# A change to a kernel

A Trainium2 kernel in Tile for eight cores. Each change is traced through the code before it is run; then its result is given, and at the end why.

## The inputs

From the reference program:

~~~python
D_MODEL = 1024
BATCH = 1
SEQ = 2048
DEPTH = 1
HEAD_DIM = 64
CONV_WIDTH = D_MODEL // 2
CONV_GROUPS = CONV_WIDTH // HEAD_DIM
CONV_K = 3
LRU_WIDTH = D_MODEL
LRU_HEADS = LRU_WIDTH // HEAD_DIM
LRU_CONV_K = 4
LRU_C = 8.0
MIX_WIDTH = CONV_WIDTH + LRU_WIDTH
IN_COLS = 3 * CONV_WIDTH + 2 * LRU_WIDTH
D_FF = 4 * D_MODEL
EPS = 1e-6
kernel_name = "hymba_style_shortconv_rglru_block"
_drawn_inputs = setup_float32
def setup_float32(seed: int = 0) -> dict:
    key = jax.random.key(0)
    ks = jax.random.split(key, 20)
    L = DEPTH
    nrm = jax.random.normal
    x = nrm(ks[0], (BATCH, SEQ, D_MODEL), jnp.float32)
    norm_mix_g = 1.0 + 0.02 * nrm(ks[1], (L, D_MODEL), jnp.float32)
    w_in = nrm(ks[2], (L, D_MODEL, IN_COLS), jnp.float32) * D_MODEL ** -0.5
    conv_w = nrm(ks[3], (L, CONV_K, CONV_WIDTH), jnp.float32) * CONV_K ** -0.5
    rnn_conv_w = nrm(ks[4], (L, LRU_CONV_K, LRU_WIDTH), jnp.float32) * LRU_CONV_K ** -0.5
    rnn_conv_b = 0.01 * nrm(ks[5], (L, LRU_WIDTH), jnp.float32)
    w_a = nrm(ks[6], (L, LRU_HEADS, HEAD_DIM, HEAD_DIM), jnp.float32) * HEAD_DIM ** -0.5
    b_a = 0.01 * nrm(ks[7], (L, LRU_WIDTH), jnp.float32)
    w_x = nrm(ks[8], (L, LRU_HEADS, HEAD_DIM, HEAD_DIM), jnp.float32) * HEAD_DIM ** -0.5
    b_x = 0.01 * nrm(ks[9], (L, LRU_WIDTH), jnp.float32)
    a_c = jax.random.uniform(ks[10], (L, LRU_WIDTH), jnp.float32, 0.9, 0.999)
    s = a_c ** (1.0 / LRU_C)
    lru_lambda = jnp.log(s) - jnp.log1p(-s)
    g_norm_conv = 1.0 + 0.02 * nrm(ks[11], (L, CONV_WIDTH), jnp.float32)
    g_norm_rnn = 1.0 + 0.02 * nrm(ks[12], (L, LRU_WIDTH), jnp.float32)
    w_out = nrm(ks[13], (L, MIX_WIDTH, D_MODEL), jnp.float32) * MIX_WIDTH ** -0.5
    norm_mlp_g = 1.0 + 0.02 * nrm(ks[14], (L, D_MODEL), jnp.float32)
    w_mlp_in = nrm(ks[15], (L, D_MODEL, D_FF), jnp.float32) * D_MODEL ** -0.5
    w_mlp_out = nrm(ks[16], (L, D_FF, D_MODEL), jnp.float32) * D_FF ** -0.5
    final_norm_g = 1.0 + 0.02 * nrm(ks[17], (D_MODEL,), jnp.float32)
    return {"x": x, "norm_mix_g": norm_mix_g, "w_in": w_in, "conv_w": conv_w,
            "rnn_conv_w": rnn_conv_w, "rnn_conv_b": rnn_conv_b,
            "w_a": w_a, "b_a": b_a, "w_x": w_x, "b_x": b_x,
            "lru_lambda": lru_lambda, "g_norm_conv": g_norm_conv,
            "g_norm_rnn": g_norm_rnn, "w_out": w_out, "norm_mlp_g": norm_mlp_g,
            "w_mlp_in": w_mlp_in, "w_mlp_out": w_mlp_out,
            "final_norm_g": final_norm_g}
def setup_float32(seed=0):
    import zlib
    import numpy as np
    out = dict(_drawn_inputs(seed))
    spreads = {}
    factors = {'b_a': 28.086,
     'b_x': 21.869,
     'g_norm_conv': 82.129,
     'g_norm_rnn': 62.939,
     'norm_mlp_g': 13.776,
     'final_norm_g': 23.358}
    for name, (base, spread) in spreads.items():
        noise = np.random.default_rng([zlib.crc32(name.encode()), seed]).standard_normal(out[name].shape)
        drawn = base * np.exp(spread * noise) if base else spread * noise
        out[name] = __import__('jax').numpy.asarray(drawn.astype(out[name].dtype))
    for name, factor in factors.items():
        out[name] = (out[name] * factor).astype(out[name].dtype)
    return out
def setup_inputs():
    return {k: jnp.asarray(v).astype(jnp.bfloat16) for k, v in setup_float32(0).items()}
~~~

## The kernel

This version passes the check below.

~~~python
from contextlib import ExitStack
import numpy as np
from concourse import bass, mybir
from concourse.libnrt import (
    PhysicalAddress,
    get_dma_mask_from_physical,
    logical_to_physical_core_id,
)
from concourse.masks import make_identity
F32 = mybir.dt.float32
BF16 = mybir.dt.bfloat16
ACT = mybir.ActivationFunctionType
ALU = mybir.AluOpType
AX = mybir.AxisListType
ENG = mybir.EngineType
D = 1024
T = 256
H = 4
EPS = 1e-6
ALL = [list(range(8))]
NC_A = 6
LNEXP = "natural_log_exp_and_others"
def input_shard_spec():
    return {}
def _core_table():
    t = np.zeros((8, 128, 65), np.float32)
    for core in range(8):
        t[core, :, 64] = float(core > 0)
        for c in range(core):
            for i in range(8):
                t[core, c * 8 + i, i * 8 + 8 - core + c] = 1.0
    return t
def _send_plan(arm):
    rank = arm.logical % 8
    first = arm.logical - rank
    phys = [logical_to_physical_core_id(first + r, arm.node_id_4 & 1, trn_type="TRN2") for r in range(8)]
    assert phys[rank] % 128 == arm.pa.phys % 128
    masks = [get_dma_mask_from_physical(p, phys[0]) for p in phys]
    return rank, phys[0], [[e for e in range(16) if m >> e & 1] for m in masks]
def kernel(tc, ins, outs):
    nc = tc.nc
    x = ins["x"][0]
    out = outs[0][0]
    w_in = ins["w_in"][0].rearrange("(k p) c -> p k c", p=128)
    w_out = ins["w_out"][0].rearrange("(k p) c -> p k c", p=128)
    w_m1 = ins["w_mlp_in"][0].rearrange("(k p) c -> p k c", p=128)
    w_m2 = ins["w_mlp_out"][0].rearrange("(k p) c -> p k c", p=128)
    table = nc.inline_tensor(_core_table(), name="core_table")
    with (
        tc.sbuf_pool(name="wts", bufs=20) as wpool,
        tc.sbuf_pool(name="const", bufs=1) as cpool,
        tc.sbuf_pool(name="work", bufs=2) as pool,
        tc.psum_pool(name="ps", bufs=8) as pp,
        tc.manual_schedule(engines={ENG.PE, ENG.Activation, ENG.DVE}),
    ):
        def bank(name):
            return pp.tile([128, 512], F32, tag="ps", name=name)
        nc.scalar.preload_act_table_set(LNEXP)
        pid = nc.sync.partition_id()
        big = cpool.tile([128, 32, T], BF16, tag="big", name="big")
        bx, gg, yg, ycn, yc = big[:, 0:8, :], big[:, 8:16, :], big[:, 16:24, :], big[:, 24:28, :], big[:, 28:32, :]
        warm = big[:, 28:30, :].rearrange("p a t -> p (a t)")
        nc.vector.memset(warm, 0.0)
        prms = [cpool.tile([128, 128], BF16, name=f"prm{i}") for i in range(4)]
        for t in prms:
            nc.vector.memset(t[:], 0.0)
        xh = pool.tile([H, D], BF16, tag="o1", bufs=1, name="xh")
        xhs = cpool.tile([128, D // 32], BF16, name="xhs")
        xt = cpool.tile([128, 2, D], BF16, name="xt")
        for b in range(2):
            nc.sync.dma_start(out=xt[:, b, :], in_=x[bass.ds(pid * T + b * 128, 128), :])
        row = {}
        def load_prm(eng, key, ap, g, r):
            n = ap.shape[0] * ap.shape[1] // 128
            eng.dma_start(out=prms[g][r:r + n, :], in_=ap.rearrange("a (k p) -> (a k) p", p=128))
            row[key] = g * 128 + r
            return r + n
        apid = nc.scalar.partition_id()
        halo = x[bass.ds((apid * T + 2048 - H) % 2048, H), :]
        nc.scalar.dma_start(out=xh[:, :], in_=halo)
        nc.scalar.dma_start(out=xhs[:, :], in_=halo.rearrange("h (s f) -> (h s) f", f=D // 32))
        identf = cpool.tile([128, 128], F32, name="identf")
        make_identity(nc, identf[:])
        load_prm(nc.gpsimd, "g_mix", ins["norm_mix_g"], 0, 0)
        bd = {}
        wi = {}
        def load_in(c, hh):
            w = wpool.tile([128, 8, 256], BF16, tag="w", name=f"wi{c}{hh}")
            nc.sync.dma_start(out=w[:], in_=w_in[:, :, c * 512 + hh * 256:c * 512 + (hh + 1) * 256])
            return w
        wi[3, 0] = load_in(3, 0)
        for key in ("w_a", "w_x"):
            bd[key] = cpool.tile([128, 8, 128], BF16, name="bd_" + key)
        r = 0
        for g, group in enumerate(((("rw", ins["rnn_conv_w"][0]), ("rb", ins["rnn_conv_b"])),
                                   (("lam", ins["lru_lambda"]), ("b_a", ins["b_a"]), ("b_x", ins["b_x"]), ("cw", ins["conv_w"][0])),
                                   (("g_nc", ins["g_norm_conv"]), ("g_nr", ins["g_norm_rnn"]), ("g_mlp", ins["norm_mlp_g"])))):
            r = 0
            for key, ap in group:
                r = load_prm(nc.gpsimd, key, ap, g + 1, r)
        for key in ("w_a", "w_x"):
            nc.vector.memset(bd[key][:], 0.0)
        def load_bd(key):
            src = ins[key][0].rearrange("(j two) i o -> two i j o", two=2)
            nc.sync.dma_start(out=bd[key][0:64, :, 0:64], in_=src[0])
            nc.sync.dma_start(out=bd[key][64:128, :, 64:128], in_=src[1])
        ctab = cpool.tile([128, 65], F32, name="ctab")
        nc.sync.dma_start(out=ctab[:, :], in_=table[bass.ds(pid, 1), :, :].rearrange("o p c -> (o p) c"))
        load_bd("w_a")
        wi[1, 0] = load_in(1, 0)
        load_bd("w_x")
        wi[3, 1] = load_in(3, 1)
        for c, hh in ((2, 0), (4, 0), (0, 0), (4, 1), (1, 1), (2, 1), (0, 1), (5, 0), (5, 1), (6, 0), (6, 1)):
            wi[c, hh] = load_in(c, hh)
        def load_rows(src, i, name):
            w = wpool.tile([128, 2, 1024], BF16, tag="w", name=name)
            nc.sync.dma_start(out=w[:], in_=src[:, 2 * i:2 * i + 2, :])
            return w
        wo = [load_rows(w_out, i, f"wo{i}") for i in range(6)]
        gfin = {}
        for parts, n in ((1, D), (2, 512), (4, 256)):
            gfin[parts] = cpool.tile([128, n], BF16, name=f"gfin{parts}")
            src = ins["final_norm_g"].rearrange("(h d) -> h d", h=parts)
            m = 128 // parts
            for h in range(parts):
                nc.sync.dma_start(out=gfin[parts][h * m:(h + 1) * m, :], in_=src[h:h + 1, :].broadcast_to([m, n]))
        held = {}
        w1 = []
        def load_w1(lo, hi):
            for i in range(lo, hi):
                w = wpool.tile([128, 8, 256], BF16, tag="w", name=f"w1_{i}")
                ld = nc.sync.dma_start(out=w[:], in_=w_m1[:, :, i * 256:(i + 1) * 256])
                if i == lo and lo:
                    tc.add_manual_dep(ld.ins, held["hin"].ins.name,
                                      mybir.DependencyInfo(mybir.DependencyClass.Sync, mybir.DependencyReason.DATA))
                w1.append(w)
        load_w1(0, 2)
        wps = bank("warm")
        def warm_up(n):
            for _ in range(n):
                nc.tensor.matmul(wps[:], lhsT=warm[:, 0:128], rhs=warm, start=True, stop=True)
        warm_up(8)
        ident = cpool.tile([128, 128], BF16, name="ident")
        nc.vector.tensor_copy(ident[:], identf[:])
        ones = cpool.tile([128, 128], BF16, name="ones")
        nc.vector.memset(ones[:], 1.0)
        epsc = cpool.tile([128, 1], F32, name="epsc")
        nc.vector.memset(epsc[:], EPS)
        ss = cpool.tile([128, 6], F32, name="ss")
        nc.vector.memset(ss[:], 0.0)
        onesf = cpool.tile([128, 128], F32, name="onesf")
        nc.vector.memset(onesf[:], 1.0)
        segs = cpool.tile([128, H], F32, name="segs")
        nc.vector.tensor_reduce(segs[:], identf[:].rearrange("a (h s) -> a h s", h=H), axis=AX.X, op=ALU.add)
        pps = pp.tile([128, 4, 128], BF16, tag="ps", name="pps")
        par = cpool.tile([128, 4, 128], F32, name="par")
        def to_cols(g):
            nc.tensor.transpose(pps[:, g, :], prms[g][:], ident[:])
            nc.vector.tensor_copy(par[:, g, 0:(8, 40, 36, 20)[g]], pps[:, g, 0:(8, 40, 36, 20)[g]])
        def col(key, j):
            return cols(key, j, 1)
        def cols(key, j, n):
            g, r = divmod(row[key] + j, 128)
            return par[:, g, r:r + n]
        xps = [pp.tile([128, 2, 512], BF16, tag="ps", name=f"xps{i}") for i in range(4)]
        def turn_rows(b):
            for d in range(8):
                nc.tensor.transpose(xps[d // 2][:, d % 2, H + b * 128:H + (b + 1) * 128], xt[:, b, d * 128:(d + 1) * 128], ident[:])
        turn_rows(0)
        every = [cpool.tile([64, 128], F32, name=f"every{b}") for b in range(2)]
        pay = cpool.tile([128, 2, 2, 4], F32, name="pay")
        junk = pool.tile([128, D], BF16, name="junk", bufs=1)
        junkv = pool.tile([128, D], BF16, tag="ob1", name="junkv", bufs=1)
        dss = cpool.tile([128, H + T], F32, name="dss")
        rsps = bank("rsps")
        def spread(c0, n, which, src):
            nc.vector.tensor_scalar_mul(dss[:, c0:c0 + n], src, ss[:, which:which + 1])
            nc.tensor.matmul(rsps[:, c0:c0 + n], lhsT=onesf[:], rhs=dss[:, c0:c0 + n], start=True, stop=True)
        def squares(b):
            nc.scalar.activation(junk[:, 0:512], xt[:, b, 0:512], ACT.Square, accum_out=ss[:, b:b + 1])
            nc.vector.scalar_tensor_tensor(junkv[:, 512:D], xt[:, b, 512:D], 1.0, xt[:, b, 512:D], ALU.mult, ALU.mult, accum_out=ss[:, 3 + b:4 + b])
            nc.vector.tensor_add(ss[:, b:b + 1], ss[:, b:b + 1], ss[:, 3 + b:4 + b])
        squares(0)
        to_cols(0)
        nc.vector.scalar_tensor_tensor(junkv[:, 0:D // 32], xhs[:], 1.0, xhs[:], ALU.mult, ALU.mult, accum_out=ss[:, 5:6])
        turn_rows(1)
        for d in range(8):
            nc.tensor.transpose(xps[d // 2][:, d % 2, 0:H], xh[:, d * 128:(d + 1) * 128], ident[0:H, 0:H])
        warm_up(2)
        squares(1)
        prs = [bank(f"xrps{i}") for i in range(2)]
        def first_two(k):
            for i in range(2):
                nc.tensor.matmul(prs[i][:, 0:H + T], lhsT=wi[3, 0][:, k, i * 128:(i + 1) * 128], rhs=xTg[:, k, :],
                                 start=(k == 0), stop=(k == 7))
        hT = cpool.tile([128, 8, H + T], BF16, tag="e4", name="hT")
        xTg = cpool.tile([128, 8, H + T], BF16, tag="c4", name="xTg")
        rsb = cpool.tile([128, H + T], F32, name="rsb")
        def turned(k):
            src = xps[k // 2][:, k % 2, 0:H + T]
            if k < 2:
                nc.scalar.activation(xTg[:, k, :], src, ACT.Copy, scale=col("g_mix", k))
            else:
                nc.vector.tensor_scalar_mul(xTg[:, k, :], src, col("g_mix", k))
        for k in range(2):
            turned(k)
            first_two(k)
        spread(0, H, 5, segs[:])
        spread(H, 128, 0, identf[:])
        spread(H + 128, 128, 1, identf[:])
        for k in range(2, 8):
            turned(k)
        nc.scalar.activation(rsb[:], rsps[:, 0:H + T], ACT.Ln, scale=1.0 / D, bias=epsc[:])
        nc.scalar.activation(rsb[:], rsb[:], ACT.Exp, scale=-0.5)
        nc.gpsimd.tensor_scalar_mul(rsb[:, 0:H], rsb[:, 0:H], ctab[:, 64:65])
        def normed(eng, k, n=1):
            eng.tensor_mul(hT[:, k:k + n, :], xTg[:, k:k + n, :], rsb[:].unsqueeze(1).broadcast_to([128, n, H + T]))
        for k in range(2, 8):
            if k == 4:
                to_cols(1)
            first_two(k)
        for k in (2, 4, 6):
            normed(nc.gpsimd, k, 2)
        normed(nc.vector, 0, 2)
        def taps(dst, raw, lo, cols, bias=None):
            n = len(cols)
            ts = []
            for k in range(n):
                t = pool.tile([128, T], BF16, tag=f"tap{k}", name=f"tap{k}")
                ts.append(t)
                if k == n - 1 and bias is not None:
                    nc.vector.tensor_scalar(t[:], raw[:, lo + k:lo + k + T], cols[k], bias, ALU.mult, ALU.add)
                else:
                    nc.vector.tensor_scalar_mul(t[:], raw[:, lo + k:lo + k + T], cols[k])
            if n == 4:
                nc.vector.tensor_add(ts[1][:], ts[0][:], ts[1][:])
                nc.vector.tensor_add(ts[3][:], ts[2][:], ts[3][:])
                nc.vector.tensor_add(dst, ts[1][:], ts[3][:])
            else:
                nc.vector.tensor_add(ts[1][:], ts[0][:], ts[1][:])
                nc.vector.tensor_add(dst, ts[1][:], ts[2][:])
        xr = cpool.tile([128, 8, T], BF16, tag="d4", name="xr")
        raws = {}
        def first_raw(j):
            raws[j] = pool.tile([128, H + T], BF16, tag="raw", bufs=3, name="raw")
            nc.vector.tensor_mul(raws[j][:], prs[j][:, 0:H + T], rsb[:])
        def taps_r(j):
            taps(xr[:, j, :], raws[j], 1, [col("rw", 8 * k + j) for k in range(4)], col("rb", j))
        first_raw(0)
        to_cols(2)
        sp4 = cpool.tile([128, 8], F32, name="sp4")
        nsp4 = cpool.tile([128, 8], F32, name="nsp4")
        hba = cpool.tile([128, 16], F32, name="hba")
        lam = cols("lam", 0, 8)
        sab = cpool.tile([128, 8], F32, name="sab")
        w1p = cpool.tile([128, 8], F32, name="w1p")
        wm1 = cpool.tile([128, 8], F32, name="wm1")
        lnw = cpool.tile([128, 8], F32, name="lnw")
        small = cpool.tile([128, 8], F32, name="small")
        neg = cpool.tile([128, 8], F32, name="neg")
        nc.scalar.activation(sab[:], lam, ACT.Abs)
        nc.scalar.activation(sab[:], sab[:], ACT.Exp, scale=-1.0)
        nc.scalar.activation(w1p[:], sab[:], ACT.Copy, bias=1.0)
        nc.scalar.activation(lnw[:], w1p[:], ACT.Ln)
        last = nc.scalar.mul(hba[:], cols("b_a", 0, 16), 0.5)
        nc.scalar.preload_act_table(ACT.Tanh)
        taps_r(0)
        nc.vector.tensor_scalar(wm1[:], w1p[:], -1.0, 1e-30, ALU.add, ALU.max)
        nc.vector.reciprocal(wm1[:], wm1[:])
        nc.vector.tensor_scalar(neg[:], lam, -4.0, 0.0, ALU.mult, ALU.max)
        nc.vector.scalar_tensor_tensor(small[:], w1p[:], 1.0, sab[:], ALU.is_equal, ALU.mult)
        nc.vector.scalar_tensor_tensor(wm1[:], wm1[:], 4.0, sab[:], ALU.mult, ALU.mult)
        nc.vector.scalar_tensor_tensor(neg[:], small[:], 4.0, neg[:], ALU.mult, ALU.add)
        nc.vector.tensor_mul(sp4[:], lnw[:], wm1[:])
        nc.vector.tensor_add(sp4[:], sp4[:], neg[:])
        last = nc.vector.tensor_scalar_mul(nsp4[:], sp4[:], -1.0)
        first_raw(1)
        cdg = big[:, 16:22, :].rearrange("p a (b t) -> p (a b) t", b=2)
        def diagonals(j):
            for i in range(3 * j, 3 * j + 3):
                w = col("cw", 4 * (i - 3 * j) + j)
                if j < 2:
                    nc.scalar.activation(cdg[:, i, :], ident[:], ACT.Copy, scale=w)
                else:
                    nc.gpsimd.tensor_scalar_mul(cdg[:, i, :], ident[:], w)
        with tc.issue_after(last.ins):
            diagonals(2)
            diagonals(3)
        def gemm_in(dst, colstart, lo, src=hT):
            c, o = divmod(colstart, 512)
            hh, o = divmod(o, 256)
            for k in range(8):
                nc.tensor.matmul(dst, lhsT=wi[c, hh][:, k, o:o + 128], rhs=src[:, k, lo:H + T],
                                 start=(k == 0), stop=(k == 7))
        tg = cpool.tile([128, 8, 2, T], BF16, tag="b8", name="tg")
        av = cpool.tile([128, 8, T], F32, tag="a8", name="av")
        m2 = cpool.tile([128, 8, T], BF16, tag="c4", name="m2")
        sta = cpool.tile([128, 8], F32, name="sta")
        y2 = cpool.tile([128, 4, T], BF16, name="y2")
        def tile_r(j):
            if j > 1:
                ps = bank("xrps")
                gemm_in(ps[:, 0:H + T], 1536 + j * 128, 0)
                raws[j] = pool.tile([128, H + T], BF16, tag="raw", bufs=3, name="raw")
                nc.scalar.copy(raws[j][:], ps[:, 0:H + T])
            if j > 0:
                taps_r(j)
        def gates(j):
            pg = bank("gps")
            nc.tensor.matmul(pg[:, 0:T], lhsT=bd["w_a"][:, j, :], rhs=xr[:, j, :], start=True, stop=True)
            nc.tensor.matmul(pg[:, T:2 * T], lhsT=bd["w_x"][:, j, :], rhs=xr[:, j, :], start=True, stop=True)
            nc.scalar.activation(tg[:, j, 0, :], pg[:, 0:T], ACT.Tanh, scale=0.5, bias=hba[:, j:j + 1], accum_out=sta[:, j:j + 1])
            nc.scalar.activation(tg[:, j, 1, :], pg[:, T:2 * T], ACT.Tanh, scale=0.5, bias=hba[:, 8 + j:9 + j])
            nc.scalar.activation(av[:, j, :], tg[:, j, 0, :], ACT.Exp, scale=nsp4[:, j:j + 1], bias=nsp4[:, j:j + 1])
            if j % 2 == 0:
                held["e2"] = pool.tile([128, 2, T], BF16, name="e2")
                held["tv"] = pool.tile([128, 2, T], BF16, name="tv")
            e2, tv = held["e2"], held["tv"]
            nc.scalar.activation(tv[:, j % 2, :], tg[:, j, 0, :], ACT.Tanh, scale=sp4[:, j:j + 1], bias=sp4[:, j:j + 1])
            if j < 6:
                nc.gpsimd.tensor_mul(e2[:, j % 2, :], av[:, j, :], av[:, j, :])
            nc.gpsimd.tensor_mul(bx[:, j, :], tg[:, j, 1, :], xr[:, j, :])
            nc.gpsimd.tensor_add(bx[:, j, :], bx[:, j, :], xr[:, j, :])
        def post2(j):
            if j == 7:
                nc.vector.tensor_mul(held["e2"][:], av[:, 6:8, :], av[:, 6:8, :])
            if j % 2:
                nc.vector.scalar_tensor_tensor(m2[:, j - 1:j + 1, :], held["e2"][:], 1.0, held["tv"][:], ALU.add, ALU.mult)
        def tile_c(j):
            pc = bank("pgc")
            gemm_in(pc[:, 0:H + T], 512 + j * 128, 0, xTg if j < 2 else hT)
            held["gc", j] = pool.tile([128, H + T], BF16, name="gc")
            if j < 2:
                nc.vector.tensor_mul(held["gc", j][:], pc[:, 0:H + T], rsb[:])
            else:
                nc.vector.tensor_copy(held["gc", j][:], pc[:, 0:H + T])
        def tile_v(j):
            pv = bank("pv")
            gemm_in(pv[:, 0:H + T], 1024 + j * 128, 0)
            cv = pool.tile([128, H + T], BF16, name="cv")
            nc.vector.tensor_mul(cv[:], held["gc", j][:], pv[:, 0:H + T])
            held["cv", j] = cv
        def tile_b(j):
            pb = bank("pgb")
            gemm_in(pb[:, 0:T], j * 128, H)
            for k in range(3):
                nc.tensor.matmul(pb[:, T:2 * T], lhsT=cdg[:, 3 * j + k, :], rhs=held["cv", j][:, 2 + k:2 + k + T],
                                 start=(k == 0), stop=(k == 2), skip_group_check=True)
            bs = pool.tile([128, T], BF16, name="bs")
            (nc.vector.tensor_copy if j == 3 else nc.scalar.copy)(bs[:], pb[:, 0:T])
            nc.vector.tensor_mul(yc[:, j, :], bs[:], pb[:, T:2 * T])
        def square_c(j):
            if j < 2:
                nc.vector.tensor_mul(y2[:, j, :], yc[:, j, :], yc[:, j, :])
            else:
                nc.scalar.activation(y2[:, j, :], yc[:, j, :], ACT.Square)
        def tile_g(j):
            if j % 2 == 0:
                held["pg", j // 2] = bank("pgg")
            o = (j % 2) * T
            gemm_in(held["pg", j // 2][:, o:o + T], 2560 + j * 128, H)
        def gelu(q):
            nc.scalar.activation(gg[:, 2 * q:2 * q + 2, :], held["pg", q][:].rearrange("p (a t) -> p a t", a=2), ACT.Gelu_apprx_tanh)
        rc = cpool.tile([128, T], F32, name="rc")
        def conv_norm():
            rcps = bank("rcps")
            for j in range(4):
                nc.tensor.matmul(rcps[:, 0:T], lhsT=ones[:], rhs=y2[:, j, :], start=(j == 0), stop=(j == 3))
            nc.scalar.activation(rc[:], rcps[:, 0:T], ACT.Ln, scale=1.0 / 512, bias=epsc[:])
            nc.scalar.activation(rc[:], rc[:], ACT.Exp, scale=-0.5)
            nc.scalar.preload_act_table(ACT.Gelu_apprx_tanh)
        def scale_conv():
            for j in range(4):
                nc.vector.scalar_tensor_tensor(ycn[:, j, :], yc[:, j, :], col("g_nc", j), rc[:], ALU.mult, ALU.mult)
        def last_gates():
            asum = cpool.tile([128, 8], F32, name="asum")
            nc.vector.scalar_tensor_tensor(asum[:], sta[:], float(T), sp4[:], ALU.add, ALU.mult)
            nc.scalar.activation(pay[:, :, 0, :], asum[:].rearrange("p (b k) -> p b k", b=2), ACT.Exp, scale=-1.0)
            nc.scalar.preload_act_table(ACT.Sqrt)
            post2(7)
        def roots(q):
            nc.scalar.activation(m2[:, 4 * q:4 * q + 4, :], m2[:, 4 * q:4 * q + 4, :], ACT.Sqrt, scale=0.25)
        def scan_two(j0):
            if j0 == 0:
                held["hl"] = cpool.tile([128, 8, T], F32, tag="b8", name="hl")
            hl = held["hl"]
            for j in (j0, j0 + 1):
                (nc.vector if j < 2 else nc.gpsimd).tensor_mul(bx[:, j, :], bx[:, j, :], m2[:, j, :])
            for j in (j0, j0 + 1):
                nc.vector.tensor_tensor_scan(hl[:, j, :], av[:, j, :], bx[:, j, :], 0.0, ALU.mult, ALU.add)
            if j0 % 4:
                nc.vector.tensor_copy(pay[:, j0 // 4, 1, :], hl[:, j0 - 2:j0 + 2, T - 1])
        cH = cpool.tile([128, 2, 32], F32, name="carS")
        ch_ = cpool.tile([128, 32], F32, name="carH")
        carries = ExitStack()
        def send_carry(b):
            cps = bank("cps")
            nc.tensor.transpose(cps[0:8, 0:128], pay[:, b].rearrange("p a k -> p (a k)"), identf[:])
            mine = cpool.tile([8, 128], F32, name=f"mine{b}")
            nc.vector.tensor_copy(mine[:], cps[0:8, 0:128])
            if b == 0:
                held["cc"] = carries.enter_context(tc.collective(replica_groups=ALL, shared_outs=[e[:] for e in every], sems=2))
            cc = held["cc"]
            held["inc", b] = cc.remote_dma_broadcast_einops(every[b][:], mine[:], remote_sem=cc.sems[b], repeat="R p f -> S (R p) f")
            if b:
                for i in range(2):
                    cc.wait_inc(cc.sems[i], held["inc", i], acquire=[every[i][:]])
                carries.close()
        def combine_carries(b):
            hin_ps = bank("hinps")
            nc.tensor.matmul(hin_ps[:, 0:64], lhsT=every[b][:], rhs=ctab[0:64, 0:64], start=True, stop=True)
            nc.vector.tensor_copy(ch_[:], hin_ps[:, 32:64])
            held["hin"] = nc.vector.tensor_tensor_scan(cH[:, b, :], hin_ps[:, 0:32], ch_[:], 0.0, ALU.mult, ALU.add)
        def rstd_bcast(ps, n, name):
            rb = cpool.tile([128, T], F32, name=name)
            nc.scalar.activation(rb[:], ps, ACT.Ln, scale=1.0 / n, bias=epsc[:])
            nc.scalar.activation(rb[:], rb[:], ACT.Exp, scale=-0.5)
            return rb
        seq = "r0 r1 c0 c1 r2 r3 v0 r4 v1 r5 b0 r6 b1 r7 c2 c3 v2 v3 b2 b3 g0 g1 g2 g3 g4 g5 g6 g7".split()
        fn = {"r": tile_r, "c": tile_c, "v": tile_v, "b": tile_b, "g": tile_g}
        before, after = {}, {}
        for i, s in enumerate(seq):
            n = int(s[1])
            if s[0] == "r":
                after.setdefault(5 if n == 1 else i + 3, []).append((gates, n))
                if n < 7:
                    before.setdefault(i + 5, []).insert(0, (post2, n))
            if s[0] == "b":
                after.setdefault(i, []).append((square_c, n))
            if s[0] == "g" and n % 2:
                after.setdefault(max(i, 22 + n // 2), []).append((gelu, n // 2))
        after.setdefault(5, []).append((to_cols, 3))
        after.setdefault(4, []).append((diagonals, 0))
        after.setdefault(6, []).append((diagonals, 1))
        after.setdefault(17, []).append((last_gates,))
        after.setdefault(18, []).insert(0, (roots, 0))
        after.setdefault(19, []).insert(0, (roots, 1))
        after.setdefault(20, []).append((nc.scalar.preload_act_table_set, LNEXP))
        for q in range(4):
            before.setdefault((20, 21, 22, 23)[q], []).append((scan_two, 2 * q))
        after.setdefault(21, []).insert(0, (conv_norm,))
        after.setdefault(23, []).append((send_carry, 0))
        before.setdefault(24, []).append((scale_conv,))
        after.setdefault(25, []).insert(0, (send_carry, 1))
        for i, s in enumerate(seq):
            for f, *n in before.get(i, []):
                f(*n)
            fn[s[0]](int(s[1]))
            for f, *n in after.get(i, []):
                f(*n)
        nc.scalar.preload_act_table_set(LNEXP)
        xcg = cpool.tile([128, 3, T], BF16, name="xcg")
        xc = cpool.tile([128, NC_A, T], BF16, name="xc")
        def conv_half(ps, d, first, resid):
            ds_ = slice(d * 128, (d + 1) * 128)
            if resid:
                for b in range(2):
                    nc.tensor.matmul(ps[:, b * 128:(b + 1) * 128], lhsT=xt[:, b, ds_], rhs=ident[:], start=(b == 0 and first), stop=False,
                                     skip_group_check=True)
            for k in range(4):
                nc.tensor.matmul(ps[:, 0:T], lhsT=wo[k // 2][:, k % 2, ds_], rhs=ycn[:, k, :], start=(k == 0 and not resid), stop=(k == 3),
                                 skip_group_check=True)
        yq = {}
        def recur(j):
            hs = pool.tile([128, T], BF16, bufs=3, name="hs")
            nc.vector.tensor_tensor_scan(hs[:], av[:, j, :], bx[:, j, :], cH[:, j // 4, 8 * (j % 4) + 7:8 * (j % 4) + 8], ALU.mult, ALU.add)
            nc.vector.scalar_tensor_tensor(yg[:, j, :], hs[:], col("g_nr", j), gg[:, j, :], ALU.mult, ALU.mult)
            yy = pool.tile([128, T], BF16, tag=f"tap{j % 4}", name="yy")
            (nc.vector if j >= 6 else nc.gpsimd).tensor_mul(yy[:], hs[:], gg[:, j, :])
            held["yy", j] = yy
        def square(j):
            yq[j] = pool.tile([128, T], BF16, bufs=3, name="yq")
            nc.scalar.activation(yq[j][:], held["yy", j][:], ACT.Square)
        for d in range(NC_A):
            ps = bank("wops")
            conv_half(ps, d, True, True)
            nc.scalar.copy(xc[:, d, :], ps[:, 0:T])
            if d < 3:
                nc.scalar.activation(xcg[:, d, :], xc[:, d, :], ACT.Copy, scale=col("g_mlp", d))
            if d == 0:
                combine_carries(0)
            if d in (1, 3):
                recur(d // 2)
            if d == 4:
                combine_carries(1)
        load_w1(2, 16)
        w2 = [load_rows(w_m2, i, f"w2_{i}") for i in range(16)]
        accs = [bank(f"acc{i}") for i in range(4)]
        rrps = bank("rrps")
        def sums(j):
            nc.tensor.matmul(rrps[:, 0:T], lhsT=ones[:], rhs=yq[j][:], start=(j == 0), stop=(j == 7))
        square(0)
        square(1)
        for j in range(8):
            if j < 6:
                recur(j + 2)
                square(j + 2)
            for d in range(8):
                nc.tensor.matmul(accs[d // 2][:, (d % 2) * T:(d % 2 + 1) * T],
                                 lhsT=wo[2 + j // 2][:, j % 2, d * 128:(d + 1) * 128], rhs=yg[:, j, :],
                                 start=(j == 0 and d % 2 == 0), stop=(j == 7), skip_group_check=True)
                if d == 2 and j > 0:
                    sums(j - 1)
                if d == 5 and j == 7:
                    sums(7)
        rr = rstd_bcast(rrps[:, 0:T], 1024, "rr")
        x2g = cpool.tile([128, 8, T], BF16, tag="d4", name="x2g")
        x2b = cpool.tile([128, 8, T], BF16, tag="e4", name="x2b")
        late = {}
        for d in range(NC_A, 8):
            i = d - NC_A
            if i % 2 == 0:
                cb_ = bank("wops2")
            late[d] = cb_[:, (i % 2) * T:(i % 2 + 1) * T]
            conv_half(late[d], d, i % 2 == 0, True)
        tmps = {}
        def gated(d):
            tmps[d] = pool.tile([128, T], BF16, tag="tmp", name="tmp")
            nc.vector.tensor_mul(tmps[d][:], rr[:], accs[d // 2][:, (d % 2) * T:(d % 2 + 1) * T])
        def residual(d):
            nc.vector.tensor_add(x2b[:, d, :], tmps[d][:], late[d] if d in late else xc[:, d, :])
        for d in range(3):
            tmpg = pool.tile([128, T], BF16, tag="tmp", name="tmpg")
            nc.vector.scalar_tensor_tensor(tmpg[:], accs[d // 2][:, (d % 2) * T:(d % 2 + 1) * T], col("g_mlp", d), rr[:], ALU.mult, ALU.mult)
            nc.vector.tensor_add(x2g[:, d, :], tmpg[:], xcg[:, d, :])
        order = [3, 4, 5, 6, 7, 0, 1, 2]
        gated(3)
        for i, d in enumerate(order):
            residual(d)
            if d > 2:
                nc.scalar.activation(x2g[:, d, :], x2b[:, d, :], ACT.Copy, scale=col("g_mlp", d))
            if i < 7:
                gated(order[i + 1])
        zs = [cpool.tile([128, 16, T], BF16, tag=t, name="z" + t) for t in ("a8", "b8")]
        def z(f):
            return zs[f // 16][:, f % 16, :]
        def m1(ps, f, k, **kw):
            i = f % 2
            nc.tensor.matmul(ps[:, i * T:(i + 1) * T], lhsT=w1[f // 2][:, k, i * 128:(i + 1) * 128], rhs=x2g[:, k, :], **kw)
        def relu2(ps, f):
            rl = pool.tile([128, 2, T], BF16, tag="e2", name="rl")
            nc.scalar.activation(rl[:], ps[:].rearrange("p (a t) -> p a t", a=2), ACT.Relu)
            nc.vector.tensor_mul(zs[f // 16][:, f % 16:f % 16 + 2, :], rl[:], rl[:])
        NF = 6
        pss = [bank(f"m1a{i}") for i in range(NF // 2)]
        for k in range(8):
            for f in range(NF):
                m1(pss[f // 2], f, k, start=(k == 0 and f % 2 == 0), stop=(k == 7), skip_group_check=True)
        for f in range(0, NF, 2):
            relu2(pss[f // 2], f)
        blocks = [(0, 128, 1), (128, 64, 2), (192, 32, 4), (224, 32, 4)]
        x2t = [cpool.tile([128, D], BF16, tag="c4", name="x2t0")]
        x2t += [cpool.tile([128, D // p], BF16, name=f"x2t{i}") for i, (_, _, p) in enumerate(blocks) if 0 < i < 3]
        s2 = cpool.tile([128, 3], F32, name="s2")
        r2 = cpool.tile([128, 3], F32, name="r2")
        comb = {}
        def tokens(i):
            t0, m, p = blocks[i]
            n = D // p
            if p == 1:
                ps = pp.tile([128, D], BF16, tag="ps", name="x2ps")
                for d in range(8):
                    nc.tensor.transpose(ps[:, d * 128:(d + 1) * 128], x2b[:, d, t0:t0 + m], ident[:])
            else:
                ps = bank("x2q")
                for d in range(n // 128):
                    for h in range(p):
                        nc.tensor.matmul(ps[h * m:(h + 1) * m, d * 128:(d + 1) * 128],
                                         lhsT=x2b[:, h * n // 128 + d, t0:t0 + m], rhs=ident[:], start=True, stop=True)
                if p not in comb:
                    comb[p] = cpool.tile([128, p, m], F32, name=f"comb{p}")
                    nc.vector.tensor_reduce(comb[p][:, 0, :], identf[:].rearrange("a (h t) -> a t h", h=p), axis=AX.X, op=ALU.add)
                    for h in range(1, p):
                        nc.vector.tensor_copy(comb[p][:, h, :], comb[p][:, 0, :])
            nc.vector.tensor_copy(x2t[i][:], ps[:, 0:n])
            nc.scalar.activation(junk[:, 0:n], x2t[i][:], ACT.Square, accum_out=s2[:, i:i + 1])
        LAST = blocks[-1][0]
        r2l = cpool.tile([128, T - LAST], F32, name="r2l")
        sq = cpool.tile([128, 8, T - LAST], BF16, name="sq")
        def square_last():
            nc.vector.tensor_mul(sq[:], x2b[:, :, LAST:T], x2b[:, :, LAST:T])
        def sum_last():
            ps = bank("sqps")
            for d in range(8):
                nc.tensor.matmul(ps[:, 0:T - LAST], lhsT=ones[:], rhs=sq[:, d, :], start=(d == 0), stop=(d == 7))
            nc.vector.tensor_scalar(r2l[:], ps[:, 0:T - LAST], 1.0 / D, EPS, ALU.mult, ALU.add)
            nc.vector.reciprocal(r2l[:], r2l[:])
        def over_pieces(ps, p, v):
            nc.tensor.matmul(ps, lhsT=comb[p][:].rearrange("a h t -> a (h t)"), rhs=v, start=True, stop=True)
        for f in range(NF, 32, 2):
            ps = bank("m1ps")
            for i in range(2):
                for k in range(8):
                    m1(ps, f + i, k, start=(k == 0), stop=(k == 7))
            relu2(ps, f)
            if f in (10, 12, 14):
                tokens((f - 10) // 2)
            if f == 16:
                square_last()
            if f == 18:
                sum_last()
            if f == 20:
                ps = bank("s2ps")
                over_pieces(ps[:, 0:1], 2, s2[:, 1:2])
                over_pieces(ps[:, 1:2], 4, s2[:, 2:3])
                nc.vector.tensor_copy(s2[:, 1:3], ps[:, 0:2])
                nc.vector.tensor_scalar(r2[:], s2[:], 1.0 / D, EPS, ALU.mult, ALU.add)
                nc.vector.reciprocal(r2[:], r2[:])
        zl = [zs[i][:, :, LAST:T] for i in range(2)]
        for i in range(2):
            nc.vector.tensor_mul(zl[i], zl[i], r2l[:].unsqueeze(1).broadcast_to([128, 16, T - LAST]))
        gat0 = wpool.tile([128, 8, D], BF16, tag="gat0", bufs=1, name="gat0")
        gats = cpool.tile([128, 8, D], BF16, tag="big", name="gats")
        gat = [gat0[:], gats[64:128], gats[0:32], gats[32:64]]
        with tc.collective(replica_groups=ALL, shared_outs=gat, sems=4) as cc:
            def ship(i, ob):
                t0, m, p = blocks[i]
                rows = out.rearrange("(r t) d -> r t d", r=8)[:, t0:t0 + m]
                for arm in tc.SwitchCoreId([ENG.Pool], n=512):
                    rank, dst, masks = _send_plan(arm)
                    pa = PhysicalAddress.from_phys(dst)
                    if rank == 0:
                        cc.wait_entry_barrier(synchronizes=[gat[i]])
                        cc.wait_inc(cc.sems[i], sum(len(e) for e in masks[1:]), acquire=[gat[i]])
                    elif p == 1:
                        cc.remote_dma(gat[i][:, rank, :], ob[:], remote_sem=cc.sems[i], pid=pa.pnc, routing_id=pa.rid,
                                      dma_engine_mask=sum(1 << e for e in masks[rank]))
                    else:
                        n = len(masks[rank]) // p
                        cc.remote_dma_fused([
                            bass.RemoteDMATransfer(
                                dma_engine_mask=sum(1 << e for e in masks[rank][h * n:(h + 1) * n]),
                                srcs=[ob[h * m:(h + 1) * m, :]],
                                dsts=[bass.Dst(gat[i][:, rank, h * D // p:(h + 1) * D // p],
                                               rid=pa.rid, pnc=pa.pnc, write_sem=cc.sems[i].sem)],
                                alu_op=bass.HOSTGEN_ALU_COPY)
                            for h in range(p)])
                with tc.If(pid == 0):
                    nc.sync.dma_start(out=rows[0].rearrange("t (h d) -> h t d", h=p), in_=ob[:])
                    nc.sync.dma_start(out=rows[1:8].rearrange("r t d -> t r d"), in_=gat[i][:, 1:8, :])
            def finish(i, o, so):
                p = blocks[i][2]
                rf = pool.tile([128, 1], F32, name="rf")
                if p > 1:
                    pq = bank("pq")
                    over_pieces(pq[:, 0:1], p, so[:])
                    so = pq
                nc.scalar.activation(rf[:], so[:, 0:1], ACT.Ln, scale=1.0 / D, bias=epsc[:])
                nc.scalar.activation(rf[:], rf[:], ACT.Exp, scale=-0.5)
                ob = pool.tile([128, D // p], BF16, tag=f"ob{p}", bufs=1 if p == 1 else 2, name="ob")
                nc.vector.scalar_tensor_tensor(ob[:], o[:], rf[:], gfin[p][:], ALU.mult, ALU.mult)
                ship(i, ob)
            pending = None
            for bi, (t0, m, p) in enumerate(blocks):
                n = min(D // p, 512)
                groups = D // p // n
                if bi < 3:
                    o = pool.tile([128, D // p], F32, tag={1: "o1", 2: "yv", 4: "hl"}[p], bufs=1 if p == 1 else 2, name="o")
                so = pool.tile([128, 2], F32, name="so")
                for g in range(groups):
                    ps = bank("m2ps")
                    gs = slice(g * n, (g + 1) * n)
                    last = bi == len(blocks) - 1
                    if last:
                        for h in range(p):
                            for d in range(n // 128):
                                nc.tensor.matmul(ps[h * m:(h + 1) * m, d * 128:(d + 1) * 128], lhsT=x2b[:, h * n // 128 + d, t0:t0 + m],
                                                 rhs=ident[:], start=(d == 0), stop=False, skip_group_check=True)
                    for f in range(32):
                        for h in range(p):
                            nc.tensor.matmul(ps[h * m:(h + 1) * m, 0:n], lhsT=z(f)[:, t0:t0 + m],
                                             rhs=w2[f // 2][:, f % 2, h * n + g * n:h * n + (g + 1) * n],
                                             start=(f == 0 and not last), stop=(f == 31), skip_group_check=last)
                        if f == 16 and pending is not None:
                            finish(*pending)
                            pending = None
                    if last:
                        o = ps[:, 0:n]
                    else:
                        nc.vector.scalar_tensor_tensor(o[:, gs], ps[:, 0:n], r2[:, bi:bi + 1], x2t[bi][:, gs], ALU.mult, ALU.add)
                    nc.scalar.activation(junk[:, gs], o[:, gs], ACT.Square, accum_out=so[:, g:g + 1])
                if groups > 1:
                    nc.vector.tensor_add(so[:, 0:1], so[:, 0:1], so[:, 1:2])
                pending = (bi, o, so[:, 0:1])
            finish(*pending)
~~~

## The check

Each version is built for the chip and then run in the instruction-level simulator with its race detector on. The run must end, and the outputs must be finite and agree with the reference within bounds. A version can fail by a data race, a semaphore race, a deadlock, NaN or inf, wrong values, a read of memory that it has not written, or a refusal by the build. The simulator fills memory that was never written with NaN and refuses most reads of bytes that still belong to an earlier tile. Tile gives a tile its slot at its first write; tiles of one tag take their slots in the order in which the code first writes them, while other ready work may be reordered; a deadlock over slots is found when the kernel is built. The race detector takes semaphore waits and drains, with what follows from them, as order. Queue order serves between TensorE's matmuls and transposes, except in the row-tile case below; on another engine it does not order a compute instruction's write after an earlier compute instruction's read, whatever the distance. It also counts as data races, when nothing orders them, two engines on one PSUM bank and 32-partition quadrant, reads included; two matmuls from different row tiles of one tiling mode into one bank and quadrant; and two Pool instructions in which different Q7 cores both read or both write the same 16 partitions, the cores being counted from each operand's start partition. A wait on an engine's compute instruction covers its earlier compute instructions. Most reads of SBUF or PSUM bytes last written under another tensor's name are refused, padding included.

## Change 1, to the kernel above

~~~diff
--- before.py
+++ after.py
@@ -424,14 +424,14 @@
             if s[0] == "r":
                 after.setdefault(5 if n == 1 else i + 3, []).append((gates, n))
                 if n < 7:
-                    before.setdefault(i + 5, []).insert(0, (post2, n))
+                    before.setdefault({1: 8, 3: 11, 5: 15}.get(n, i + 5), []).insert(0, (post2, n))
             if s[0] == "b":
                 after.setdefault(i, []).append((square_c, n))
             if s[0] == "g" and n % 2:
                 after.setdefault(max(i, 22 + n // 2), []).append((gelu, n // 2))
         after.setdefault(5, []).append((to_cols, 3))
         after.setdefault(4, []).append((diagonals, 0))
-        after.setdefault(6, []).append((diagonals, 1))
+        after.setdefault(8, []).append((diagonals, 1))
         after.setdefault(17, []).append((last_gates,))
         after.setdefault(18, []).insert(0, (roots, 0))
         after.setdefault(19, []).insert(0, (roots, 1))
~~~

### Trace

1. The diff, hunk by hunk. First line: the `before` slot of `post2(n)` changes from i + 5 to 8, 11, 15 for n = 1, 3, 5; even n keep i + 5. It touches the tiles `e2`, `tv` (work pool, bufs 2) and `m2` (tag c4). Second line: `diagonals(1)` moves from after 6 to after 8; it touches `cdg` blocks 3 to 5 inside `big`. No shape, semaphore or PSUM bank changes.

2. Indices in `seq`: r0 0, r1 1, c0 2, c1 3, r2 4, r3 5, v0 6, r4 7, v1 8, r5 9, b0 10, r6 11, b1 12, r7 13, c2 14, c3 15, v2 16, v3 17. From `after.setdefault(5 if n == 1 else i + 3, ...)`, the gates run as follows: gates(0) after 3, gates(1) after 5, gates(2) after 7, gates(3) after 8, gates(4) after 10, gates(5) after 12, gates(6) after 14, gates(7) after 16.

3. Even `post2`: n = 0 lands before 5, n = 2 before 9, n = 4 before 12, n = 6 before 16. With `if j % 2:` false and j not 7, they emit nothing. Their position is of no consequence.

4. `post2(1)`, old position before 6: gates(1) had run after 5 and gates(2) came after 7, so `held["e2"]` was the pair (0, 1). The new position is before 8. Does anything rebind the handle between? gates(2), after 7, meets `if j % 2 == 0:` and executes `held["e2"] = pool.tile([128, 2, T], BF16, name="e2")`, and likewise for `tv`. The loop emits the after-list of 7 before the before-list of 8. So `post2(1)` looks up `held["e2"]` and `held["tv"]` at trace time and gets the tiles of pair (2, 3).

5. What is written in those tiles by then? gates(2) writes `tv[:, 0, :]` on the Activation queue and `e2[:, 0, :]` on Pool. The halves `[:, 1, :]` come from gates(3), after 8, which is later in program order than `post2(1)`. The instruction reads whole tiles: `scalar_tensor_tensor(m2[:, 0:2, :], held["e2"][:], 1.0, held["tv"][:], ...)`. Half 1 of both, 256 BF16 per partition, is therefore read before its first write. Tile's dependency tracking cannot repair this: the later write by gates(3) becomes a write after a read.

6. Which bytes lie there? Tag `e2` has two slots; pair (0, 1) took the first, so pair (2, 3) takes the second, whose half 1 no earlier tile of the tag has written. The other user of the tag, `rl`, comes far later. The same holds for `tv`. The simulator holds NaN there.

7. `post2(3)`, now before 11: gates(4) after 10 has rebound the handles to pair (4, 5), which reuse the first slot. Half 1 there was last written as pair (0, 1)'s tile, by gates(1). It is a read of bytes that still belong to an earlier tile, which the simulator refuses. `post2(5)`, now before 15, follows gates(6) after 14 and takes pair (6, 7) in the second slot, whose half 1 belongs to pair (2, 3). `post2(7)` alone gets its own pair.

8. Could the shift instead end in a slot deadlock? Pair (0, 1)'s last accessors are now gates(0) and gates(1), so its slot is freed earlier than before. `post2(3)` waits only on gates(4)'s writes, already ahead of it on their queues. The first write of `m2` in the c4 slot needs the readers of `xTg` finished: `tile_c(1)` at 3 is the last in program order, before 8. No cycle appears.

9. `diagonals(1)` after 8: the Activation queue writes `cdg` blocks 3 to 5. The reader is `tile_b(1)` at 12, `lhsT=cdg[:, 3 * j + k, :]`; `tile_b(0)` at 10 reads blocks 0 to 2, written after 4. `col("cw", ...)` needs `to_cols(2)`, which ran before the sequence. The operands are unchanged, and this move closes.

10. Weighing: the wrong handle in `post2(1)` is fixed by trace order and is met on every schedule. The first thing wrong is a read of never-written halves of `e2` and `tv`. The stale-tile reads of `post2(3)` and `post2(5)` come next in the code. The forecast is a failure by a read of unwritten memory, with a NaN report as the nearest alternative.

Verdict before the run: it reads memory that it has not written, or goes out of bounds (chance of passing: 2 in 100).

### Result

The version read memory that it had not written, or went out of bounds.

~~~text
concourse.bass_interp.WorkerFailure: Worker process crashed during simulation: 1 (exit code 1), 2 (exit code 1), 3 (exit code 1), 4 (exit code 1), 5 (exit code 1), 6 (exit code 1), 7 (exit code 1), 8 (exit code 1)
Worker 1 raised RuntimeError: Attempt to read data for sbuf tensor e2_521 (id: 107) accessed memory that's partially uninitialized
(The other workers' errors are in this exception's `raised`, and on stderr.)
~~~

## Trying a fix

Steps 4 and 5 found it. Worker 1's `e2_521` is, by its name, an `e2` tile; likely pair (2, 3), read by `post2(1)`. `id: 107` identifies the tensor. A repair can key both handles by pair, in `gates` and `post2`, which also mends n = 3 and 5.

~~~diff
--- before.py
+++ after.py
@@ -314,7 +314,7 @@
             nc.scalar.activation(av[:, j, :], tg[:, j, 0, :], ACT.Exp, scale=nsp4[:, j:j + 1], bias=nsp4[:, j:j + 1])
             if j % 2 == 0:
-                held["e2"] = pool.tile([128, 2, T], BF16, name="e2")
-                held["tv"] = pool.tile([128, 2, T], BF16, name="tv")
-            e2, tv = held["e2"], held["tv"]
+                held["e2", j // 2] = pool.tile([128, 2, T], BF16, name="e2")
+                held["tv", j // 2] = pool.tile([128, 2, T], BF16, name="tv")
+            e2, tv = held["e2", j // 2], held["tv", j // 2]
             nc.scalar.activation(tv[:, j % 2, :], tg[:, j, 0, :], ACT.Tanh, scale=sp4[:, j:j + 1], bias=sp4[:, j:j + 1])
             if j < 6:
@@ -324,7 +324,7 @@
         def post2(j):
             if j == 7:
-                nc.vector.tensor_mul(held["e2"][:], av[:, 6:8, :], av[:, 6:8, :])
+                nc.vector.tensor_mul(held["e2", 3][:], av[:, 6:8, :], av[:, 6:8, :])
             if j % 2:
-                nc.vector.scalar_tensor_tensor(m2[:, j - 1:j + 1, :], held["e2"][:], 1.0, held["tv"][:], ALU.add, ALU.mult)
+                nc.vector.scalar_tensor_tensor(m2[:, j - 1:j + 1, :], held["e2", j // 2][:], 1.0, held["tv", j // 2][:], ALU.add, ALU.mult)
         def tile_c(j):
             pc = bank("pgc")
~~~

Each `post2` now reads the pair that its two `gates` calls filled. The risk is slots, because the delayed reads keep two pairs live and `bufs` is 2. `post2(1)` before 8 precedes `gates(4)` after 10, and `post2(3)` before 11 precedes `gates(6)` after 14, so each reuse waits only on earlier work. No allocation is added, and `diagonals(1)` after 8 still precedes `tile_b(1)` at 12. A pass is very likely. Chance of passing: 95 in 100.

The patched version passed the check.

The run confirms that the patched version passes in the simulator (it was not run on a chip). It does not test any hunk alone. The patch cures the fault and gives up no part of the change. Instead, `post2` could be handed its pair's tiles. The forecast's "Each `post2` now reads the pair that its two `gates` calls filled" is false for `post2(7)`: there `gates` fills only `tv`, and `post2(7)` writes `e2` itself.

## Why change 1 failed

The check's rule decides the case: `scalar_tensor_tensor` may not read memory that was never written, and a whole-tile operand reads both halves. `held` is a Python dictionary, looked up while the code is traced. Before the change `post2(1)`, `post2(3)` and `post2(5)`, before 6, 10 and 14, preceded the rebinding by `gates` after 7, 10 and 14.

A chip would be harmed too, though this was not run: by the code, `m2[:, 0:2, :]` would be computed from another pair's values and from whatever the unwritten half holds.

The trace in hindsight. The forecast was right, and by the real cause. Steps 4 and 5 decided it, and the recount of `seq` agrees. Step 7 is wrong on one point: `if j < 6:` keeps gates(6) from writing `e2`, so at `post2(5)` the `e2` tile of pair (6, 7) has no written half and, its first write being in `post2(7)`, no slot yet; only its `tv` tile has half 0 written. The result shows the crash on an `e2` tile; it likely is the read in `post2(1)`, since the message names no instruction. The wrong reads of `post2(3)` and `post2(5)` forecast in step 7 do not show in the message; the patched version lacks them, since each pair has its own key. The moves of `diagonals(1)` and of the `post2` slots remain in the patched version, which bears out step 9 in the simulator only. Step 8 is borne out by the failing version itself: it was built and reached the simulator, and a deadlock over slots is found when the kernel is built.

To carry over. When a call that reads a tile through a shared Python handle is moved later in a software pipeline, list the calls between the old and new place that rebind the handle, and check which tile it names at the new place and which halves are written.
